# A change to a kernel

A Trainium2 kernel in raw Bass. Each change is traced through the code before it is run; then its result is given, and at the end why.

## The inputs

From the reference program:

~~~python
D_MODEL = 2048
BATCH = 1
SEQ = 256
DEPTH = 2
N_META = 16
N_A = DEPTH // 2
N_B = DEPTH - N_A
HG_KDIM = 128
HG_HEADS = D_MODEL // HG_KDIM
HG_FDIM = HG_HEADS * HG_KDIM
HG_VDIM = D_MODEL // HG_HEADS
CHUNK = 64
FOX_HEADS = 16
FOX_HDIM = D_MODEL // FOX_HEADS
Q_BLOCK = 128
EPS = 1e-6
MASK_VALUE = -1e30
DEPTH_2 = 1
D_MIX = D_MODEL
CONV_CH = D_MIX // 2
HEAD_DIM = 64
N_Q_HEADS = (D_MIX - CONV_CH) // HEAD_DIM
N_KV_HEADS = 2
GQA_GROUP = N_Q_HEADS // N_KV_HEADS
ATTN_CH = N_Q_HEADS * HEAD_DIM
KV_CH = N_KV_HEADS * HEAD_DIM
IN_COLS = 2 * CONV_CH + ATTN_CH + 2 * KV_CH
CONV_K = 31
WINDOW = 128
BLOCK = 128
ROT_DIM = HEAD_DIM // 4
ROPE_THETA = 500000.0
N_KEYS = 128
N_EXPERTS = N_KEYS * N_KEYS
PEER_HEADS = 8
PEER_KEY_DIM = 256
PEER_HALF = PEER_KEY_DIM // 2
PEER_TOPK = 16
PEER_CHUNK = 128
_drawn_inputs = setup_inputs
def setup_inputs(seed=0):
    out = dict(first_inputs(seed))
    for name, value in second_inputs(seed + 1).items():
        if name != "x":
            out[name + "_2"] = value
    return out
def setup_inputs(seed=0):
    import zlib
    import numpy as np
    out = dict(_drawn_inputs(seed))
    spreads = {}
    factors = {'gamma_lb': 3.989,
     'a_out_norm': 2.921,
     'kv_norm': 5.494,
     'fox_b_f': 3.08,
     'fox_k_norm': 7.097,
     'b_norm': 5.394,
     'b_q_norm': 7.122,
     'norm1_g_2': 9.299,
     'conv_ln_g_2': 28.96,
     'conv_ln_b_2': 30.04,
     'q_norm_g_2': 31.841,
     'k_norm_g_2': 32.836,
     'attn_sinks_2': 57.656,
     'norm2_g_2': 21.488,
     'b_in_2': 8.0,
     'conv_dw_b_2': 8.0}
    for name, (base, spread) in spreads.items():
        noise = np.random.default_rng([zlib.crc32(name.encode()), seed]).standard_normal(out[name].shape)
        drawn = base * np.exp(spread * noise) if base else spread * noise
        out[name] = __import__('jax').numpy.asarray(drawn.astype(out[name].dtype))
    for name, factor in factors.items():
        out[name] = (out[name] * factor).astype(out[name].dtype)
    return out
~~~

## The kernel

This version passes the check below. Parts that the changes do not touch are left out, as marked.

~~~python
from contextlib import ExitStack
import numpy as np
import concourse.bass as bass
from concourse import mybir
ALU = mybir.AluOpType
ACT = mybir.ActivationFunctionType
F32 = mybir.dt.float32
F32R = mybir.dt.float32r
BF16 = mybir.dt.bfloat16
U32 = mybir.dt.uint32
I32 = mybir.dt.int32
AX_X = mybir.AxisListType.X
P = 128
D = 2048
KT = D // P
META = 16
SEQ = 256
L = META + SEQ
# ... lines 19 to 24 left out
CONV_T = 8
# ... lines 26 to 31 left out
T_HGRN = 0
T_AOUT = T_HGRN + 4 * HEADS
T_KV = T_AOUT + KT
T_FORGET = T_KV + 2 * HEADS
T_QZ = T_FORGET + 1
T_BOUT = T_QZ + 2 * HEADS
T_CONV = T_BOUT + KT
CONV_AT = (0, 2, 4, 6, 10, 13, 16, 19)
T_SWK = T_CONV + 8
T_SWV = T_SWK + 1
Q_AT = (12, 15, 18, 21, 22, 23, 24, 25)
T_WOUT = T_CONV + 2 * CONV_T + 2 + len(Q_AT)
# ... lines 44 to 50 stand in the diff
N_UP = (SEG - EARLY, SEG)
UP_AT = (EARLY, 0)
# ... lines 53 to 56 left out
STEP = 8
N_ACT = 18
PARAMS = {}
# ... lines 60 to 67 left out
CONSTS = {}
# ... lines 69 to 79 left out
def constants():
    c = np.zeros((P, N_CONSTS), np.float32)
    def put(name, a):
        at, n = CONSTS[name]
# ... lines 84 to 90 left out
    for base in (0, HD):
# ... lines 92 to 114 left out
    k1, k2 = np.arange(META + P)[None, :], np.arange(L)[None, :]
# ... lines 116 to 125 left out
def static(v):
    return isinstance(v, int)
def need(eng, sem, value):
    if not static(value) or value > 0:
        eng.wait_ge(sem, value)
def within(i, n):
    return not static(i) or 0 <= i < n
class Chain:
    def __init__(self, eng, sem):
        self.eng, self.sem, self.base, self.n = eng, sem, 0, 0
    def link(self, ins):
        ins.then_inc(self.sem, 1)
        self.n += 1
        self.eng.wait_ge(self.sem, self.base + self.n)
# ... lines 140 to 149 left out
        self.base, self.n = total + (count - full - 1) * per, 0
# ... lines 151 to 154 left out
class Tile:
    def __init__(self, base, i, s, turn=4):
        self.q = (base + s) % 4
# ... lines 158 to 167 stand in the diff
def build(nc, hT_in, params_in, consts_in, masks_in, pos_in, keys_in, w_in, u_in, v_in, out):
    with ExitStack() as ctx:
        def sem(name):
            return ctx.enter_context(nc.semaphore(name))
        def tensor(stack, name, shape, dt=F32, **kw):
            return stack.enter_context(nc.sbuf_tensor(name, shape, dt, **kw))
# ... lines 174 to 177 left out
        e = Named()
        with ExitStack() as st:
# ... lines 180 to 185 stand in the diff
        raw = tensor(ctx, "raw", [P, 4, D])
        tensor(ctx, "gap", [P, P + 16])
# ... lines 188 to 195 stand in the diff
        bank = [ctx.enter_context(nc.psum_tensor(f"bank{i}", [P, 512], F32)) for i in range(4)]
        bank_pair = [ctx.enter_context(nc.psum_tensor(f"banks{i}", [P, 2, 512], F32)) for i in (4, 6)]
        bank += [pair[:, i, :] for pair in bank_pair for i in range(2)]
        g = Named()
        with ExitStack() as st:
            (g.qr, g.fr, g.vr, g.zr, g.qs, g.fg, g.kk, g.zs, g.sq_q, g.sq_f, g.sq_z, g.logf, g.cum, g.dmid, g.dlast,
             g.e_mid, g.e_nmid, g.e_cum, g.e_last, g.qi, g.ki, g.qe, g.ks, g.osq, g.lnv, g.rn, g.on, g.mm) = (
                tensor(st, "g_" + name, [P, L]) for name in ("qr", "fr", "vr", "zr", "qs", "fg", "kk", "zs", "sq_q",
                                                             "sq_f", "sq_z", "logf", "cum", "dmid", "dlast", "e_mid",
                                                             "e_nmid", "e_cum", "e_last", "qi", "ki", "qe", "ks",
                                                             "osq", "lnv", "rn", "on", "mm"))
# ... lines 207 to 216 left out
        with ExitStack() as st:
# ... lines 218 to 232 left out
            with ExitStack() as s2:
                (f.qr, f.qn, f.zr, f.zz, f.mm) = (
                    tensor(s2, "fq_" + name, [P, SEQ]) for name in ("qr", "qn", "zr", "zz", "mm"))
                f.qsq, f.zsig, f.qrn = sq2[:, 0, 0:SEQ], sq2[:, 1, 0:SEQ], root[:, 0:SEQ]
                f.vs = tensor(s2, "f_vs", [P, L])
                f.pr = tensor(s2, "f_pr", [P, MASK_F])
                f.pt = tensor(s2, "f_pt", [P, 4, P])
                f.v1 = tensor(s2, "f_v1", [P, P])
# ... lines 241 to 257 stand in the diff
            c.nsink = tensor(st, "c_nsink", [P, 16])
            c.eye = tensor(st, "c_eye", [P, P], BF16)
            c.band = tensor(st, "c_band", [P, MASK_S], BF16)
            c.cv = tensor(st, "c_cv", [P, CONV_T, SEQ])
            c.v = tensor(st, "c_v", [P, 2, P])
# ... lines 263 to 268 stand in the diff
        e.gates = tensor(ctx, "e_gates", [P, 3, SEQ, 2], BF16)
        e.iota = tensor(ctx, "e_iota", [P, SUBKEYS], BF16)
        SPREAD_BYTES = STEP * (SUBKEYS + 4 * SEG)
        with ExitStack() as st:
# ... lines 273 to 284 left out
        with ExitStack() as st:
# ... lines 286 to 299 left out
            r.cf = tensor(st, "r_cf", [P, 2, GROUPS * TOPK, 2], BF16)
# ... lines 301 to 307 stand in the diff
        def con(name, rows=P):
            at, n = CONSTS[name]
            return consts[0:rows, at:at + n]
        token_at = {nc.scalar: 0, nc.vector: 0, nc.gpsimd: 0}
        def lone(eng):
# ... lines 313 to 322 left out
        def at3(t, j, cols=slice(None)):
            return t[:, bass.ds(j, 1), cols]
# ... lines 325 to 333 left out
        w_lo_done = [sem("w_lo_done0"), sem("w_lo_done1")]
        halves_done = sem("halves_done")
        evacuated = sem("evacuated")
        x_hi_done = sem("x_hi_done")
        x_split = sem("x_split")
# ... lines 339 to 348 left out
        cols_all, cols_q = slice(0, L), slice(META, L)
        block = ctx.enter_context(nc.Block())
# ... lines 351 to 362 stand in the diff
            n = cols.stop - cols.start
            need(te, evacuated, t.n - 1 - skipped)
            ps = bank[t.q % 2][:, 0:n] if ps is None else ps
            for half in halves:
# ... lines 367 to 373 stand in the diff
                    te.matmul(ps, hi, x[0][:, kk, cols], start=(kk == 0), stop=False)
# ... lines 375 to 381 stand in the diff
                te.wait_ge(w_loaded[t.q], 16 * t.m + 16)
            ps = bank[t.q % 2][:, 0:n]
            for kk in pieces:
                last = te.matmul(ps, raw[:, t.q, kk * P:(kk + 1) * P], x[:, kk, 0:n], start=(kk == 0),
                                 stop=(kk == KT - 1))
                if kk % 8 == 7:
                    last.then_inc(halves_done, 1)
        def landed(eng, t):
            eng.wait_ge(halves_done, 2 * t.n + 2)
        def proj_ps(t, n):
            return bank[t.q % 2][:, 0:n]
        SUM = bank[2]
# ... lines 394 to 402 stand in the diff
            t = Tile(base, 0, tile)
# ... lines 404 to 406 left out
            for kk in kks:
                if kk % 8 == 0:
                    te.wait_ge(w_lo_done[kk // 8], t.k + 1)
                te.wait_ge(x_split, SPLITS[base] - KT + kk + 1)
                slot, k = (2 * t.q + kk // 8) % 4, kk % 8
# ... lines 412 to 415 left out
                if kk == 7 and tile == 0:
                    last.then_inc(halves_done, 1)
                if kk == KT - 1:
                    last.then_inc(halves_done, 1 + tile)
        SQ_BEFORE = {T_AOUT: 4, T_BOUT: 4 + 16, T_WOUT: 4 + 32}
        def out_tensor(te, ch, spec):
            base, x, cols, _, _, _ = spec
            n = cols.stop - cols.start
            if base not in FIRST:
                te.wait_ge(x_split, SPLITS[base])
# ... lines 426 to 434 left out
        def out_sum(te, base, n):
            te.wait_ge(sq_added, ADDED_BEFORE[base] + KT)
            te.wait_ge(root_done, {T_AOUT: 1, T_BOUT: 2, T_WOUT: 3}[base])
# ... lines 438 to 443 left out
        def out_scalar(act, ch, spec):
            base, _, cols, gain, y, _ = spec
            n = cols.stop - cols.start
            def body(i):
                for s in range(4):
                    j, t = out_steps(base, i, s)
                    if splits_next(base, j) and not split_before(base, j):
                        split_hi(act, t.next())
# ... lines 452 to 463 stand in the diff
                            .then_inc(sq_done, 1)
# ... lines 465 to 472 left out
        def out_vector(ve, ch, spec, halves):
            base, _, cols, gain, y, nroot = spec
            n = cols.stop - cols.start
            def body(i):
                for s in range(4):
                    j, t = out_steps(base, i, s)
                    if within(j - 1, KT):
                        ve.wait_ge(halves_done, 2 * t.n)
                        ve.tensor_tensor(at3(hT, j - 1, cols), one3(bank[(t.q + 3) % 4 % 2][:, 0:n]),
                                         at3(hT, j - 1, cols), ALU.add).then_inc(evacuated, 1)
# ... lines 483 to 489 stand in the diff
                                                ALU.mult, ALU.subtract).then_inc(x_split, 1)
                    if within(j - 1, KT):
# ... lines 492 to 496 left out
                            ins = ve.tensor_tensor(root[:, 0:n], root[:, 0:n], sq2[:, (s - 1) % 2, 0:n], ALU.add)
# ... lines 498 to 504 stand in the diff
        ROOT_AFTER = {T_AOUT: 2, T_BOUT: 3, T_WOUT: 4}
        def out_pool(po, ch, spec, halves):
# ... lines 507 to 538 left out
        def hgrn_tensor(te, ch):
# ... lines 540 to 547 left out
            def first_half(t, half):
                ps = bank[t.q % 2][:, 0:L]
                te.wait_ge(w_lo_done[half], t.k + 1)
                slot = (2 * t.q + half) % 4
                for k in range(8):
                    kk = half * 8 + k
                    te.wait_ge(x_split, kk + 1)
# ... lines 555 to 558 left out
                last.then_inc(halves_done, 1)
# ... lines 560 to 570 left out
            def body(h):
# ... lines 572 to 584 left out
                if within(p, HEADS):
# ... lines 586 to 589 left out
                    te.transpose(B_VT[0:META, 2 * P:3 * P], g.vr[:, 0:META], con("ident")).then_inc(vT_done, 1)
# ... lines 591 to 1142 left out
        def conv_tile(k, gate):
            return Tile(T_CONV + CONV_AT[k] + gate, 0, 0)
        def conv_gate(act, k):
            act.wait_ge(evacuated, conv_tile(k, 1).n + 1)
            need(act, hconv_done, k)
            act.activation(c.sg[:], c.gr[:], ACT.Sigmoid, bias=par("b_in", CONV_T + k)).then_inc(csig_done, 1)
        def conv_evac_a(ve, k):
            landed(ve, conv_tile(k, 0))
            ve.tensor_tensor(c.ar[:], proj_ps(conv_tile(k, 0), SEQ), rinv[:, 0:SEQ], ALU.mult).then_inc(evacuated, 1)
        def conv_evac_g(ve, k):
            landed(ve, conv_tile(k, 1))
            need(ve, csig_done, k)
            ve.tensor_tensor(c.gr[:], proj_ps(conv_tile(k, 1), SEQ), rinv[:, 0:SEQ], ALU.mult).then_inc(evacuated, 1)
        def conv_steps(ve, k, first, part=(0, 1)):
            j = k + 1
            if first:
# ... lines 1159 to 1161 left out
                ve.tensor_copy(c.wt[:, 0:TAPS], par("conv_w", (j - 1) * TAPS, TAPS)).then_inc(wt_set, 1)
# ... lines 1163 to 1171 left out
            if not first and 1 in part:
# ... lines 1173 to 1181 left out
                ve.tensor_tensor(at3(c.cv, j - 1), one3(c.acc[:]), one3(c.acc1[:]), ALU.add).then_inc(cv_done, 1)
# ... lines 1183 to 1194 left out
        def side_sum(po, j):
            po.wait_ge(side_products_done, j)
            for m, w in enumerate((4, 2, 1)):
                ins = po.tensor_tensor(c.side[:, 0:w, :], c.side[:, 0:w, :], c.side[:, w:2 * w, :], ALU.add)
                if w > 1:
                    ins.then_inc(side_step, 1)
                    po.wait_ge(side_step, 2 * (j - 1) + m + 1)
            ins.then_inc(side_done, 1)
# ... lines 1203 to 1215 left out
        half_p = (slice(0, HD), slice(HD, P))
        BLOCKS = (slice(0, P), slice(P, MASK_S))
        X_ORDER = (("att", 0), ("att", 1), ("att", 2), ("att", 3), ("att", 4), ("att", 5), ("conv", 0), ("conv", 2),
                   ("att", 6), ("conv", 4), ("conv", 6), ("att", 7))
        CONV_SPLIT_AT = {8: (0, 2), 9: (4, 6)}
# ... lines 1221 to 1227 stand in the diff
                    return at
        def q_tile(j):
            return Tile(T_CONV + Q_AT[j], 0, 0)
        def swa_sum(te, j):
# ... lines 1232 to 1235 left out
            te.matmul(PS_SUM, c.mask[:, MASK_S + P:TAB_S], c.qsq[:], start=True, stop=True).then_inc(S.q_sum, 1)
        def swa_rot(te, j):
            te.wait_ge(S.q_n, j + 1)
            te.matmul(PS_ROT, c.mask[:, MASK_S:MASK_S + P], c.qn[:], start=True, stop=True).then_inc(S.q_rot, 1)
# ... lines 1240 to 1251 left out
        def swa_transposes(te, j):
# ... lines 1253 to 1256 left out
            if j == FREE:
                te.wait_ge(S.rstd, 1)
            for hh in range(2):
                for n in range(3):
                    at = slice(n * P, (n + 1) * P)
                    last = te.transpose(PS_TR[:, hh, at], c.pr[:, hh, at], con("ident"))
            last.then_inc(S.tr, 1)
        def swa_out(te, j):
# ... lines 1265 to 1267 left out
            else:
                te.wait_ge(x_split, x_count("att", j - 1))
# ... lines 1270 to 1274 left out
        def wout_piece(te, tile, k0):
            t = Tile(T_WOUT, 0, tile)
            if k0 == 8:
                te.wait_ge(evacuated, t.n - 1)
                te.wait_ge(w_lo_done[0], t.k + 1)
                te.wait_ge(w_lo_done[1], t.k + 1)
# ... lines 1281 to 1287 stand in the diff
                last = te.matmul(ps, lo, xa[0][:, kk, 0:SEQ], start=False, stop=(kk == KT - 1))
            if k0 == KT - 2:
                last.then_inc(halves_done, 2)
        def conv_sums(te):
            te.wait_ge(cv_done, CONV_T)
# ... lines 1293 to 1295 left out
        def conv_squares(te):
            for m in range(2):
                te.wait_ge(S.csq, m + 1)
                for k in range(4 * m, 4 * m + 4):
# ... lines 1300 to 1309 stand in the diff
            te.wait_ge(xn1_done, KT // 2)
            project_conv(0, 0, range(0, 8))
            out_sum(te, T_BOUT, SEQ)
# ... lines 1313 to 1323 stand in the diff
            project_conv(IN_PRELUDE - 1, 0, range(8, 16))
            project_conv(IN_PRELUDE - 1, 1, range(0, 8))
# ... lines 1326 to 1374 left out
        def swa_scalar(act, ch):
# ... lines 1376 to 1395 stand in the diff
            for s in range(1, NQ + 2):
                j = s - 1
                if j < NQ:
                    act.wait_ge(evacuated, q_tile(j).n + 1)
                    need(act, S.q_sum, j)
                    need(act, S.q_n, j)
# ... lines 1402 to 1407 stand in the diff
                    need(act, S.o, j)
                    for hh in range(2):
                        last = act.activation(c.pt[:, hh, :], PS_TR[:, hh, :], ACT.Copy)
                    last.then_inc(S.trc, 1)
# ... lines 1412 to 1417 stand in the diff
                    for m in range(2):
                        act.activation(c.side[:, 4 * m:4 * m + 4, :], c.cv[:, 4 * m:4 * m + 4, :], ACT.Square)\
                            .then_inc(S.csq, 1)
                if s == FREE + 3:
                    act.wait_ge(S.scaled, 1)
                    for k in range(CONV_T):
                        ins = act.activation(c.side[:, k, :], c.cv[:, k, :], ACT.Sigmoid, bias=par("ln_b", k),
                                             scale=par("ln_g", k))
# ... lines 1426 to 1428 left out
                if s in CONV_SPLIT_AT:
                    for k in CONV_SPLIT_AT[s]:
                        act.wait_ge(S.cm, k // 2 + 1)
                        act.activation(xa[0][:, k:k + 2, 0:SEQ], c.cv[:, k:k + 2, :], ACT.Copy)\
                            .then_inc(x_hi_done, 2)
                if s in (5, 6):
                    split_hi(act, Tile(T_WOUT, 0, s - 5))
                if 0 <= j:
                    act.wait_ge(S.o, j + 1)
                    act.activation(xa[0][:, CONV_T + j, 0:SEQ], PS_O, ACT.Copy).then_inc(x_hi_done, 1)
# ... lines 1439 to 1449 left out
        def q_root(act, ch, j, with_conv):
# ... lines 1451 to 1455 left out
            act.activation(c.qrn[:], c.qrn[:], ACT.Exp, scale=-0.5).then_inc(S.q_rn, 1)
            if with_conv:
                act.activation(c.rstd[:], c.rstd[:], ACT.Exp, scale=-0.5).then_inc(S.rstd, 1)
        def swa_vector(ve, ch):
            def lo_att(j):
                ve.wait_ge(x_hi_done, x_count("att", j))
                ve.tensor_tensor(xa[1][:, CONV_T + j, 0:SEQ], PS_O, xa[0][:, CONV_T + j, 0:SEQ].bitcast(F32),
                                 ALU.subtract).then_inc(x_split, 1)
            def lo_conv(k):
                ve.wait_ge(x_hi_done, x_count("conv", k))
                ve.tensor_tensor(xa[1][:, k:k + 2, 0:SEQ], c.cv[:, k:k + 2, :],
                                 xa[0][:, k:k + 2, 0:SEQ].bitcast(F32), ALU.subtract).then_inc(x_split, 2)
# ... lines 1468 to 1486 left out
            ve.tensor_scalar(c.half[:], c.t1[:], 0.5, None, ALU.mult).then_inc(S.table, 1)
# ... lines 1488 to 1490 left out
            ve.tensor_scalar(c.nsink[:], par("sinks", 0, 16), -1.0, None, ALU.mult)
            ch.link(ve.tensor_scalar(c.wt[:, TAPS:TAPS + 1], par("swq_g"), HD ** -0.5, None, ALU.mult))
# ... lines 1493 to 1501 stand in the diff
            conv_steps(ve, IN_PRELUDE - 2, False)
            ve.wait_ge(S.table, 2)
            ch.link(ve.tensor_tensor(c.cos[:], c.cos[:], c.cos[:], ALU.mult))
            ch.link(ve.tensor_scalar(c.cos[:], c.cos[:], -2.0, 1.0, ALU.mult, ALU.add))
            landed(ve, Tile(T_SWV, 0, 0))
            ve.tensor_tensor(c.vr[:], proj_ps(Tile(T_SWV, 0, 0), SEQ), rinv[:, 0:SEQ], ALU.mult).then_inc(evacuated, 1)
            ve.wait_ge(S.k_rn, 1)
# ... lines 1509 to 1514 stand in the diff
            conv_steps(ve, IN_PRELUDE - 1, True)
            for s in range(1, NQ + 2):
                j = s - 1
                k = IN_PRELUDE - 1 + s
# ... lines 1519 to 1540 left out
                if s == FREE + 1:
                    ve.wait_ge(S.mean, 1)
                    ve.scalar_tensor_tensor(c.cv[:], one3(PS_MEAN).broadcast_to([P, CONV_T, SEQ]),
                                            -1.0 / (CONV_T * P), c.cv[:], ALU.mult, ALU.add).then_inc(S.cen, 1)
                j = s - 1
                if j < NQ:
                    ve.wait_ge(S.q_rn, j + 1)
                    need(ve, S.q_rot, j)
                    ve.scalar_tensor_tensor(c.qn[:], c.q1[:], c.wt[:, TAPS:TAPS + 1], c.qrn[:], ALU.mult, ALU.mult)\
                        .then_inc(S.q_n, 1)
# ... lines 1551 to 1556 stand in the diff
                    conv_evac_g(ve, k)
                if s in CONV_SPLIT_AT:
# ... lines 1559 to 1571 left out
                if s == FREE + 2:
                    ve.wait_ge(S.rstd, 1)
# ... lines 1574 to 1578 left out
        def both(ap, j):
            return ap.rearrange("p (h n) -> p h n", h=2)[:, :, j:j + 1].broadcast_to([P, 2, 2])
        def rotary(ve, ch, src, dst, done):
            ve.tensor_tensor(dst[:], src[:], c.cos[:], ALU.mult)
# ... lines 1583 to 1590 stand in the diff
        R = Named()
        (R.sub, R.top, R.soft) = (
            sem("r_" + name) for name in ("sub", "top", "soft"))
        B_SUB = (bank[3], bank[4])
        R_BANKS = (0, 1, 5, 6)
# ... lines 1596 to 1605 left out
        def route_tensor(te, ch):
            te.wait_ge(evacuated, T_PEERQ)
# ... lines 1608 to 1626 left out
        def keep(act, t, h, p):
# ... lines 1628 to 1630 left out
            act.activation(at3(e.coef, u), one3(e.hid[:, UP_KEPT[p] % 2, :]), ACT.Gelu).then_inc(kept, 1)
        def route_scalar(act, ch):
# ... lines 1633 to 1645 left out
            act.activation(e.gate[:], e.gate[:], ACT.Exp).then_inc(R.soft, 1)
        def route_vector(ve, ch):
# ... lines 1648 to 1715 left out
            ve.wait_ge(w_lo_done[0], T_PEERQ + 1 - NATIVE)
# ... lines 1717 to 1739 left out
        def top8(ve, ch, src, val, idx, tile=None):
            work = r.work[:, :, 0:src(0).shape[1]]
# ... lines 1742 to 1750 left out
        def next8(ve, ch, width, val, idx):
            work = r.work[:, :, 0:width]
# ... lines 1753 to 1768 left out
        STEPS = SEQ // STEP
# ... lines 1770 to 1777 left out
        def slots_scalar(act, ch):
# ... lines 1779 to 1783 left out
            act.activation(e.slot_gate, bank[4][:, 0:SEQ], ACT.Copy).then_inc(slots_in, 1)
# ... lines 1785 to 1789 left out
        STATIC_UP = 32
# ... lines 1791 to 1800 stand in the diff
            end = STATIC_UP if N_UP[g_] == STATIC_UP else STATIC_UP - 1
            plan, hid, act, gated = [], 0, 0, 0
            for j in range(end + 1):
# ... lines 1804 to 1815 left out
                rest = range(gated, j if j == end else gated)
# ... lines 1817 to 1820 left out
        def spread_step(te, g_, q):
            b, at = q % 2, q + g_ * STEPS
            te.wait_ge(cols_set, at + 1)
# ... lines 1824 to 1831 left out
        def up_project(te, t, ps):
            for half in range(2):
                te.wait_ge(w_lo_done[half], t.k + 1)
                slot = (2 * t.q + half) % 4
# ... lines 1836 to 1841 left out
                last.then_inc(halves_done, 1)
# ... lines 1843 to 1861 left out
        def spread_in_of(act, g_, q):
            first = EARLY if g_ == 0 else 0
            if g_ == 0:
                act.wait_ge(multiplied, q + 1)
            else:
                act.wait_ge(spread, q + g_ * STEPS + 1)
            act.activation(e.coef[:, first:SEG, q * STEP:(q + 1) * STEP],
                           S_BANKS[q % 2][:].rearrange("p (c e) -> p e c", c=STEP)[:, first:SEG, :], ACT.Copy)\
                .then_inc(spread_in, 1)
        def multiply_kept(ve, q):
            ve.wait_ge(spread, q + 1)
            if q == 0:
                ve.wait_ge(kept, EARLY)
            now = e.coef[:, 0:EARLY, q * STEP:(q + 1) * STEP]
            ve.tensor_tensor(now, S_BANKS[q % 2][:].rearrange("p (c e) -> p e c", c=STEP)[:, 0:EARLY, :], now,
                             ALU.mult).then_inc(multiplied, 1)
# ... lines 1878 to 1881 left out
        def first_hi(act, g_):
            act.wait_ge(coef_done, UP_BEFORE[g_] + 1)
            act.activation(e.coef_first[:], e.coef[:, 0, :], ACT.Copy).then_inc(coef_hi_done, 1)
# ... lines 1885 to 1888 left out
        def up_scalar(act, ch, g_):
            for j, (_, _, acts, _) in enumerate(up_plan(g_)):
# ... lines 1891 to 1894 left out
                if j < STATIC_UP and (g_ or j >= UP_FIRST[0]):
# ... lines 1896 to 1905 stand in the diff
                for s in range(4):
                    j, t = 4 * i + s, Tile(T_U[g_], i, s)
                    if within(j, N_UP[g_]):
                        split_hi(act, t.next())
# ... lines 1910 to 1919 left out
        def operands(ve, g_, q):
            b, at = q % 2, q + g_ * STEPS
# ... lines 1922 to 1927 left out
            ve.wait_ge(one_set, at + 1)
# ... lines 1929 to 1950 left out
        def hidden(ve, g_, j):
            t = Tile(T_U[g_], j // 4, j % 4)
            landed(ve, t)
            need(ve, gelu_done, j - 1 + UP_BEFORE[g_])
            ve.tensor_tensor(e.hid[:, j % 2, :], up_ps(t.q), rinv[:, 0:SEQ], ALU.mult).then_inc(evacuated, 1)
        def gated(ve, g_, j):
            ve.wait_ge(gelu_done, j + 1 + UP_BEFORE[g_])
            k = UP_AT[g_] + j
            ve.tensor_tensor(at3(e.coef, k), one3(e.act[:, j % N_ACT, :]), at3(e.coef, k), ALU.mult)\
# ... lines 1960 to 1967 stand in the diff
                for q in steps_of(g_, 0):
                    operands(ve, g_, q)
                flush(ve, g_ - 1)
# ... lines 1971 to 1984 stand in the diff
                    gated(ve, g_, k)
# ... lines 1986 to 1993 stand in the diff
                for k in rest:
# ... lines 1995 to 1997 left out
            def body(i):
                for s in range(4):
                    j, t = 4 * i + s, Tile(T_U[g_], i, s)
                    ve.wait_ge(halves_done, 2 * t.n)
# ... lines 2002 to 2018 left out
        def down_tensor(te, ch, g_):
            te.wait_ge(evacuated, T_V[g_] - g_ * SEG - 1)
            te.wait_ge(spread_in, STEPS * (g_ + 1))
            def body(i):
                for s in range(4):
# ... lines 2024 to 2028 left out
                    for half in range(2):
                        te.wait_ge(w_lo_done[half], t.k + 1)
                        slot = (2 * t.q + half) % 4
# ... lines 2032 to 2043 left out
                        if not (final and g_ == SEGS - 1):
                            last.then_inc(halves_done, 1)
            ch.run(body, 0, SEG // 4 - 1, 1)
        def down_scalar(act, ch, g_):
            def coef_hi(j, b):
                act.activation(one3(e.coef_hi[:, b, :]), at3(e.coef, j), ACT.Copy).then_inc(coef_hi_done, 1)
            act.wait_ge(coef_done, UP_BEFORE[g_] + N_UP[g_])
            def body(i):
                for s in range(4):
# ... lines 2053 to 2055 left out
                    if within(j + 1, SEG):
                        act.wait_ge(halves_done, 2 * t.n)
# ... lines 2058 to 2080 left out
        def flush(ve, g_):
            ve.wait_ge(halves_done, 2 * (T_V[g_] + SEG))
# ... lines 2083 to 2145 left out
        def _(act):
# ... lines 2147 to 2157 left out
            act.wait_ge(x_split, SPLITS[T_WOUT])
# ... lines 2159 to 2195 left out
def kernel(**inputs):
# ... lines 2197 to 2199 left out
    def cols(v):
# ... lines 2201 to 2218 left out
    first = [x for h in range(PEER_HEADS)
             for x in (pq[2 * h], u[4 * h], pq[2 * h + 1], u[4 * h + 1], u[4 * h + 2], u[4 * h + 3])]
# ... lines 2221 to 2227 stand in the diff
        np.stack(mixer), tiles(wo2),
        np.stack(first)])
    assert w_all.shape[0] == TILES
    pk = np.zeros((P, N_PARAMS), np.float32)
    def put(name, v):
        at, n = PARAMS[name]
# ... lines 2234 to 2268 left out
~~~

## The check

Each version is built for the chip and then run in the instruction-level simulator with its race detector on. The run must end, and the outputs must be finite and agree with the reference within bounds. A version can fail by a data race, a semaphore race, a deadlock, NaN or inf, wrong values, a read of memory that it has not written, or a refusal by the build. The simulator fills memory that was never written with NaN and refuses most reads of bytes that still belong to an earlier tile.

## Change 1, to the kernel above

~~~diff
--- before.py
+++ after.py
@@ -44,7 +44,8 @@
 T_PEERQ = T_WOUT + KT
 EARLY = 32
 TILES = T_PEERQ + 2 * PEER_HEADS + EARLY
-NATIVE = T_WOUT - T_CONV
+SPLIT_AT = (3, 5, 7, 8, 9, 11, 12, 14, 15, 17, 18, 20, 21)
+NATIVE = T_WOUT - T_CONV - len(SPLIT_AT)
 SUBKEYS = 128
 SEGS = 2
 SEG = SUBKEYS // SEGS
@@ -158,10 +159,18 @@
         self.m = i * (turn // 4) + (base + s) // 4
         self.n = 4 * self.m + self.q
         self.k = self.n - (NATIVE if base >= T_WOUT else 0)
+        self.w, self.free = self.q % 2, None
+        if T_CONV <= base < T_WOUT and base - T_CONV in SPLIT_AT:
+            at = SPLIT_AT.index(base - T_CONV)
+            self.k, self.w = T_CONV + at, at % 2
+            self.free = T_CONV + SPLIT_AT[at - 2] if at > 1 else T_CONV - 1 - at
+        if base == T_WOUT and static(i) and 4 * i + s < 2:
+            self.free = T_CONV + SPLIT_AT[4 * i + s - 2]
     def next(self):
         t = Tile.__new__(Tile)
-        t.k = T_CONV if static(self.n) and self.n == T_WOUT - 1 else self.k + 1
+        t.k = self.k + 1
         t.q = (self.q + 1) % 4
+        t.w, t.free = t.q % 2, None
         t.m = self.m + (self.q == 3)
         t.n = self.n + 1
         return t
@@ -180,6 +189,8 @@
             e.hid = tensor(st, "e_hid", [P, 2, SEQ])
         with ExitStack() as st:
             e.coef_hi = tensor(st, "e_coef_hi", [P, 2, SEQ], F32R)
+        with ExitStack() as st:
+            e.rest = tensor(st, "e_rest", [P, 2, SEQ])
         sq2 = tensor(ctx, "sq2", [P, 2, L])
         with ExitStack() as st:
             wlo = tensor(st, "wlo", [P, 4, D], F32R)
@@ -188,8 +199,6 @@
         token = tensor(ctx, "token", [P, 24])
         whi = tensor(ctx, "whi", [P, 4, D // 2], F32R)
         hT = tensor(ctx, "hT", [P, KT, L])
-        with ExitStack() as st:
-            xn1 = tensor(st, "xn1", [P, KT, SEQ])
         xb = (tensor(ctx, "xb_hi", [P, KT, L], F32R), tensor(ctx, "xb_lo", [P, KT, L], F32R))
         innermost = ExitStack()
         xa = (tensor(innermost, "xa_hi", [P, KT, L], F32R), tensor(innermost, "xa_lo", [P, KT, L], F32R))
@@ -241,17 +250,19 @@
                 f.pm = tensor(s2, "f_pm", [P, 3, P])
         c = Named()
         with ExitStack() as st:
-            (c.gr, c.ar, c.sg, c.kr, c.vr, c.v1, c.k1, c.qr, c.q1, c.qsq, c.qrn, c.qn, c.qf, c.t1,
-             c.half, c.cos, c.sin, c.rstd, c.ksq, c.krn) = (
-                tensor(st, "c_" + name, [P, SEQ]) for name in ("gr", "ar", "sg", "kr", "vr", "v1", "k1",
+            (c.gr, c.ar, c.sg, c.vr, c.v1, c.k1, c.qr, c.q1, c.qsq, c.qrn, c.qn, c.qf, c.t1,
+             c.half, c.cos, c.sin, c.rstd) = (
+                tensor(st, "c_" + name, [P, SEQ]) for name in ("gr", "ar", "sg", "vr", "v1", "k1",
                                                                "qr", "q1", "qsq", "qrn", "qn", "qf", "t1",
-                                                               "half", "cos", "sin", "rstd", "ksq", "krn"))
+                                                               "half", "cos", "sin", "rstd"))
             c.hc = tensor(st, "c_hc", [P, SEQ + TAPS - 1])
             c.acc = tensor(st, "c_acc", [P, SEQ])
             c.acc1 = tensor(st, "c_acc1", [P, SEQ])
             c.side = tensor(st, "c_side", [P, 8, SEQ])
             c.kn = tensor(st, "c_kn", [P, SEQ])
             c.kf = tensor(st, "c_kf", [P, SEQ])
+            with ExitStack() as s2:
+                (c.kr, c.ksq, c.krn) = (tensor(s2, "c_" + name, [P, SEQ]) for name in ("kr", "ksq", "krn"))
             c.pr = tensor(st, "c_pr", [P, 2, MASK_S])
             c.pt = tensor(st, "c_pt", [P, 2, MASK_S])
             c.wt = tensor(st, "c_wt", [P, TAPS + 1])
@@ -263,6 +274,7 @@
             c.mask = tensor(st, "c_mask", [P, TAB_S])
             c.stat = tensor(st, "c_stat", [P, 2, 16])
             c.posi = tensor(st, "c_posi", [P, SEQ], I32)
+            xn1 = tensor(st, "xn1", [P, KT, SEQ])
         innermost.close()
         e.slots = tensor(ctx, "e_slots", [P, 2, SEQ, 2], BF16)
         e.slot_gate = root[:, 0:SEQ]
@@ -301,7 +313,6 @@
             r.oh = tensor(st, "r_oh", [P, GROUPS * TOPK, TOPK], BF16)
             r.st = tensor(st, "r_st", [P, 2, GROUPS * PEER_HEADS])
             r.vals = tensor(st, "r_vals", [P, GROUPS, SLOTS])
-            e.rest = r.work
         def par(name, j=0, n=1, rows=P):
             at = PARAMS[name][0]
             return params[0:rows, bass.ds(at + j, n)]
@@ -351,12 +362,12 @@
         def split_hi(act, t):
             act.wait_ge(w_loaded[t.q], 16 * t.m + 16)
             for half in range(2):
-                need(act, halves_done, 2 * t.n + half - 3 if not static(t.n) or t.n not in RESUMED else 2 * T_CONV)
-                act.activation(whi[:, (2 * t.q + half) % 4, :], raw[:, t.q, half * 1024:(half + 1) * 1024],
+                need(act, halves_done, 2 * t.n + half - 3 if t.free is None else 2 * t.free + half + 1)
+                act.activation(whi[:, 2 * t.w + half, :], raw[:, t.q, half * 1024:(half + 1) * 1024],
                                ACT.Copy).then_inc(w_hi_done, 1)
         def split_lo(eng, t, half):
             eng.wait_ge(w_hi_done, 2 * t.k + half + 1)
-            slot, at = (2 * t.q + half) % 4, slice(half * 1024, (half + 1) * 1024)
+            slot, at = 2 * t.w + half, slice(half * 1024, (half + 1) * 1024)
             eng.tensor_tensor(wlo[:, t.q, at], raw[:, t.q, at], whi[:, slot, :].bitcast(F32),
                               ALU.subtract).then_inc(w_lo_done[half], 1)
         def project(te, t, x, cols, skipped=0, ps=None, halves=(0, 1)):
@@ -367,7 +378,7 @@
                 te.wait_ge(w_lo_done[half], t.k + 1)
                 if static(t.n) and t.n in FIRST:
                     te.wait_ge(x_split, SPLITS[t.n] - (8 if half == 0 else 0))
-                slot = (2 * t.q + half) % 4
+                slot = 2 * t.w + half
                 for k in range(8):
                     kk = half * 8 + k
                     hi, lo = whi[:, slot, k * P:(k + 1) * P], wlo[:, t.q, kk * P:(kk + 1) * P]
@@ -375,7 +386,6 @@
                     te.matmul(ps, hi, x[1][:, kk, cols], start=False, stop=False)
                     last = te.matmul(ps, lo, x[0][:, kk, cols], start=False, stop=(kk == KT - 1))
                 last.then_inc(halves_done, 1)
-        RESUMED = (T_WOUT, T_WOUT + 1)
         def project_fp32(te, t, x, n, pieces=range(KT)):
             if pieces[0] == 0:
                 te.wait_ge(evacuated, t.n - 1)
@@ -394,9 +404,9 @@
         def out_steps(base, i, s):
             j = 4 * i + s
             return j, Tile(base, i, s)
-        OUT = ((T_AOUT, xb, cols_all, "kv_norm", xa, 1), (T_BOUT, xa, cols_q, "norm1", xn1, 3),
+        OUT = ((T_AOUT, xb, cols_all, "kv_norm", xa, 1), (T_BOUT, xa, cols_q, "norm1", xb, 3),
                (T_WOUT, xa, cols_q, "norm2", xb, 4))
-        SPLITS = {T_HGRN: 16, T_AOUT: 32, T_KV: 48, T_QZ: 64, T_BOUT: 80, T_WOUT: 96, T_PEERQ: 112}
+        SPLITS = {T_HGRN: 16, T_AOUT: 32, T_KV: 48, T_QZ: 64, T_BOUT: 80, T_CONV: 96, T_WOUT: 112, T_PEERQ: 128}
         FIRST = (T_AOUT, T_KV, T_QZ, T_BOUT, T_PEERQ)
         def out_piece(te, base, tile, kks):
             x, n = (xb, L) if base == T_AOUT else (xa, SEQ)
@@ -452,12 +462,11 @@
                     if within(j - 1, KT):
                         act.wait_ge(evacuated, t.n)
                         lone(act)
+                        act.activation(at3(y[0], j - 1, slice(0, n)), at3(hT, j - 1, cols), ACT.Copy,
+                                       scale=par(gain, j - 1)).then_inc(x_hi_done, 1)
                         if base == T_BOUT:
-                            act.activation(at3(y, j - 1), at3(hT, j - 1, cols), ACT.Copy, scale=par(gain, j - 1))\
+                            act.activation(at3(xn1, j - 1), at3(hT, j - 1, cols), ACT.Copy, scale=par(gain, j - 1))\
                                 .then_inc(xn1_done, 1)
-                        else:
-                            act.activation(at3(y[0], j - 1, slice(0, n)), at3(hT, j - 1, cols), ACT.Copy,
-                                           scale=par(gain, j - 1)).then_inc(x_hi_done, 1)
                         need(act, sq_added, ADDED_BEFORE[base] + j - 2)
                         lone(act)
                         act.activation(one3(sq2[:, (s - 1) % 2, 0:n]), at3(hT, j - 1, cols), ACT.Square)\
@@ -483,7 +492,7 @@
                     if splits_next(base, j) and not split_before(base, j):
                         for half in halves:
                             split_lo(ve, t.next(), half)
-                    if within(j - 1, KT) and base != T_BOUT:
+                    if within(j - 1, KT):
                         ve.wait_ge(x_hi_done, SPLITS[base] + j)
                         ve.scalar_tensor_tensor(at3(y[1], j - 1, slice(0, n)), at3(hT, j - 1, cols),
                                                 par(gain, j - 1), at3(y[0], j - 1, slice(0, n)).bitcast(F32),
@@ -498,7 +507,7 @@
                         ins.then_inc(sq_added, 1)
                     if static(j) and j == KT:
                         break
-            ve.wait_ge(w_lo_done[0], base + 1 if base < T_WOUT else T_CONV + 2)
+            ve.wait_ge(w_lo_done[0], base + 1 if base < T_WOUT else T_WOUT + 2 - NATIVE)
             ch.run(body, 1, 3, 2)
             ve.wait_ge(root_done, ROOT_AFTER[base])
             ve.reciprocal(rinv[:, 0:n], root[:, 0:n]).then_inc(rinv_done, 1)
@@ -1221,7 +1230,7 @@
         IN_PRELUDE = 5
         FREE = CONV_T - IN_PRELUDE + 1
         def x_count(kind, k):
-            at = SPLITS[T_BOUT]
+            at = SPLITS[T_CONV]
             for what in X_ORDER:
                 at += 2 if what[0] == "conv" else 1
                 if what == (kind, k):
@@ -1281,7 +1290,7 @@
             te.wait_ge(x_split, x_count("att", k0 - 7) if k0 >= 8 else x_count("conv", k0))
             ps = bank[t.q % 2][:, 0:SEQ]
             for kk in (k0, k0 + 1):
-                slot, k = (2 * t.q + kk // 8) % 4, kk % 8
+                slot, k = 2 * t.w + kk // 8, kk % 8
                 hi, lo = whi[:, slot, k * P:(k + 1) * P], wlo[:, t.q, kk * P:(kk + 1) * P]
                 te.matmul(ps, hi, xa[0][:, kk, 0:SEQ], start=(kk == 8), stop=False)
                 te.matmul(ps, hi, xa[1][:, kk, 0:SEQ], start=False, stop=False)
@@ -1300,10 +1309,15 @@
                     last = te.matmul(PS_VAR, con("ones"), c.side[:, k, :], start=(k == 0), stop=(k == CONV_T - 1))
             last.then_inc(S.var, 1)
         def swa_tensor(te, ch):
+            def project_any(t, pieces):
+                if t.free is None:
+                    project_fp32(te, t, xn1, SEQ, pieces)
+                else:
+                    project(te, t, xb, slice(0, SEQ), halves=range(pieces[0] // 8, pieces[-1] // 8 + 1))
             def project_q(j, pieces):
-                project_fp32(te, q_tile(j), xn1, SEQ, pieces)
+                project_any(q_tile(j), pieces)
             def project_conv(k, gate, pieces=range(KT)):
-                project_fp32(te, conv_tile(k, gate), xn1, SEQ, pieces)
+                project_any(conv_tile(k, gate), pieces)
             def wout_pieces(*which):
                 for tile, k0 in which:
                     wout_piece(te, tile, k0)
@@ -1313,11 +1327,12 @@
             te.wait_ge(xn1_done, KT)
             project_conv(0, 0, range(8, 16))
             project_conv(0, 1)
+            te.wait_ge(x_split, SPLITS[T_CONV])
             for k in range(1, IN_PRELUDE - 1):
                 project_conv(k, 0)
                 project_conv(k, 1)
-            project_fp32(te, Tile(T_SWK, 0, 0), xn1, SEQ)
-            project_fp32(te, Tile(T_SWV, 0, 0), xn1, SEQ)
+            project_any(Tile(T_SWK, 0, 0), range(KT))
+            project_any(Tile(T_SWV, 0, 0), range(KT))
             project_conv(IN_PRELUDE - 1, 0, range(0, 8))
             te.wait_ge(S.k_bias, 1)
             te.matmul(PS_SUM, c.mask[:, MASK_S + P:TAB_S], c.ksq[:], start=True, stop=True).then_inc(S.k_sum, 1)
@@ -1376,20 +1391,30 @@
             act.wait_ge(S.table, 1)
             act.activation(c.sin[:], c.t1[:], ACT.Sin)
             act.activation(c.cos[:], c.half[:], ACT.Sin).then_inc(S.table, 1)
+            split_hi(act, conv_tile(1, 1))
             for k in range(IN_PRELUDE - 1):
+                if k == IN_PRELUDE - 2:
+                    split_hi(act, Tile(T_SWV, 0, 0))
                 conv_gate(act, k)
                 side_products(act, k + 1)
+                if k < IN_PRELUDE - 3:
+                    split_hi(act, conv_tile(k + 2, 1))
+                if k == IN_PRELUDE - 3:
+                    split_hi(act, Tile(T_SWK, 0, 0))
             act.wait_ge(evacuated, T_SWK + 1)
             act.activation(c.ksq[:], c.kr[:], ACT.Square, bias=par("b_in", 24))
             act.activation(c.k1[:], c.kr[:], ACT.Identity, bias=par("b_in", 24)).then_inc(S.k_bias, 1)
+            split_hi(act, conv_tile(IN_PRELUDE - 1, 1))
             act.wait_ge(evacuated, T_SWV + 1)
             act.activation(c.v1[:], c.vr[:], ACT.Identity, bias=par("b_in", 25)).then_inc(S.v_bias, 1)
+            split_hi(act, q_tile(0))
             root_tables(act)
             act.wait_ge(S.k_sum, 1)
             ch.link(act.activation(c.krn[:], PS_SUM, ACT.Ln, bias=con("eps"), scale=1.0 / HD))
             act.activation(c.krn[:], c.krn[:], ACT.Exp, scale=-0.5).then_inc(S.k_rn, 1)
             conv_gate(act, IN_PRELUDE - 1)
             root_tables(act)
+            split_hi(act, conv_tile(IN_PRELUDE, 1))
             side_products(act, IN_PRELUDE)
             act.wait_ge(S.v_tr, 1)
             act.activation(c.v[:], PS_V.rearrange("p (a b) -> p a b", a=2), ACT.Copy).then_inc(S.v_copy, 1)
@@ -1402,6 +1427,8 @@
                     act.activation(c.qsq[:], c.qr[:], ACT.Square, bias=par("b_in", 16 + j))
                     act.activation(c.q1[:], c.qr[:], ACT.Identity, bias=par("b_in", 16 + j)).then_inc(S.q_bias, 1)
                     q_root(act, ch, j, s == FREE + 2)
+                if s < FREE:
+                    split_hi(act, q_tile(s))
                 j = s - 2
                 if 0 <= j:
                     act.wait_ge(S.tr, j + 1)
@@ -1412,6 +1439,8 @@
                 if s < FREE:
                     conv_gate(act, IN_PRELUDE - 1 + s)
                     root_tables(act)
+                    if s < FREE - 1:
+                        split_hi(act, conv_tile(IN_PRELUDE + s, 1))
                 if s == FREE + 1:
                     act.wait_ge(S.cen, 1)
                     act.wait_ge(acc1_done, CONV_T)
@@ -1493,9 +1522,13 @@
             ve.wait_ge(rinv_done, 2)
             for k in range(IN_PRELUDE - 1):
                 conv_evac_a(ve, k)
+                if k == IN_PRELUDE - 2:
+                    split_lo(ve, Tile(T_SWK, 0, 0), 0)
                 if k > 0:
                     conv_steps(ve, k - 1, False)
                 conv_evac_g(ve, k)
+                if k == IN_PRELUDE - 2:
+                    split_lo(ve, Tile(T_SWV, 0, 0), 0)
                 conv_steps(ve, k, True)
             landed(ve, Tile(T_SWK, 0, 0))
             ve.tensor_tensor(c.kr[:], proj_ps(Tile(T_SWK, 0, 0), SEQ), rinv[:, 0:SEQ], ALU.mult).then_inc(evacuated, 1)
@@ -1509,6 +1542,7 @@
             ve.scalar_tensor_tensor(c.kn[:], c.k1[:], par("swk_g"), c.krn[:], ALU.mult, ALU.mult)\
                 .then_inc(S.k_n, 1)
             conv_evac_a(ve, IN_PRELUDE - 1)
+            split_lo(ve, q_tile(0), 0)
             ve.wait_ge(S.k_rot, 1)
             rotary(ve, ch, c.kn, c.kf, S.k_f)
             conv_evac_g(ve, IN_PRELUDE - 1)
@@ -1551,6 +1585,8 @@
                     ve.wait_ge(S.q_rot, j + 1)
                     need(ve, S.sc, j)
                     rotary(ve, ch, c.qn, c.qf, S.q_f)
+                if s < FREE:
+                    split_lo(ve, q_tile(s), 0)
                 if s == FREE:
                     conv_steps(ve, k - 1, False, (1,))
                 if s < FREE:
@@ -1583,8 +1619,24 @@
             ch.link(ve.tensor_tensor(c.t1[:], PS_ROT, c.sin[:], ALU.mult))
             ve.tensor_tensor(dst[:], dst[:], c.t1[:], ALU.add).then_inc(done, 1)
         def swa_pool(po, ch):
-            for k in range(CONV_T):
+            def both(t):
+                split_lo(po, t, 0)
+                split_lo(po, t, 1)
+            both(conv_tile(1, 1))
+            for k in range(IN_PRELUDE - 2):
                 side_sum(po, k + 1)
+                if k < IN_PRELUDE - 3:
+                    both(conv_tile(k + 2, 1))
+            split_lo(po, Tile(T_SWK, 0, 0), 1)
+            split_lo(po, Tile(T_SWV, 0, 0), 1)
+            side_sum(po, IN_PRELUDE - 1)
+            both(conv_tile(IN_PRELUDE - 1, 1))
+            split_lo(po, q_tile(0), 1)
+            for k in range(IN_PRELUDE, CONV_T):
+                side_sum(po, k)
+                both(conv_tile(k, 1))
+                split_lo(po, q_tile(k - IN_PRELUDE + 1), 1)
+            side_sum(po, CONV_T)
             for tile in range(2):
                 for half in range(2):
                     split_lo(po, Tile(T_WOUT, 0, tile), half)
@@ -1791,10 +1843,9 @@
         def up_ps(q):
             return bank[U_BANKS[q % 4]][:, 0:SEQ]
         UP_FIRST = (3, 0)
-        HIDDEN_FIRST = 2
         def steps_of(g_, j):
             k = j - UP_FIRST[g_]
-            upto = lambda k: min((8 * k + (0, 4)[g_]) // 5, STEPS)
+            upto = lambda k: min((8 * k + 4) // 5, STEPS)
             return range(upto(k), upto(k + 1)) if k >= 0 else ()
         def up_plan(g_):
             last = max(j for j in range(STATIC_UP) if steps_of(g_, j))
@@ -1896,10 +1947,10 @@
                     split_hi(act, Tile(T_U[g_], j // 4, j % 4).next())
                 if j == 0 and g_:
                     act.wait_ge(coef_split, SEG * g_)
-                for q in steps_of(g_, j - 1):
-                    spread_in_of(act, g_, q)
                 for k in acts:
                     gelu(act, g_, k)
+                for q in steps_of(g_, j):
+                    spread_in_of(act, g_, q)
             if N_UP[g_] == STATIC_UP:
                 return
             def body(i):
@@ -1960,8 +2011,6 @@
                 .then_inc(coef_done, 1)
         def up_vector(ve, ch, g_):
             if g_ == 0:
-                for k in range(HIDDEN_FIRST):
-                    hidden(ve, g_, k)
                 gate_parts(ve, ch)
                 ve.wait_ge(w_lo_done[1], T_U[0] + UP_FIRST[0] + 1 - NATIVE)
             else:
@@ -1971,14 +2020,14 @@
             last = max(j for j in range(STATIC_UP) if steps_of(g_, j))
             for j, (gates, hids, _, rest) in enumerate(up_plan(g_)):
                 steps = steps_of(g_, j)
+                if g_ == 0:
+                    for q in steps_of(g_, j - 1):
+                        multiply_kept(ve, q)
                 if j or g_ == 0:
                     for q in steps[:1]:
                         operands(ve, g_, q)
                 if j < STATIC_UP and (g_ or j >= UP_FIRST[0]):
                     both_lo(ve, Tile(T_U[g_], j // 4, j % 4).next())
-                if g_ == 0:
-                    for q in steps_of(g_, j - 1):
-                        multiply_kept(ve, q)
                 if j == last + 1:
                     ve.wait_ge(spread_in, STEPS * (g_ + 1))
                 for k in gates:
@@ -1986,8 +2035,7 @@
                 if j == N_UP[g_]:
                     first_lo(ve, g_)
                 for k in hids:
-                    if g_ or k >= HIDDEN_FIRST:
-                        hidden(ve, g_, k)
+                    hidden(ve, g_, k)
                 if j or g_ == 0:
                     for q in steps[1:]:
                         operands(ve, g_, q)
@@ -2221,7 +2269,7 @@
     ct, kvt2, qt = interleave(tiles(w2[:, :C]), tiles(w2[:, C:2 * C])), tiles(w2[:, 3 * C:]), tiles(q_w)
     at = {**{x + i: ct[2 * k + i] for k, x in enumerate(CONV_AT) for i in range(2)},
           **{T_SWK - T_CONV + i: kvt2[i] for i in range(2)}, **{x: qt[j] for j, x in enumerate(Q_AT)}}
-    mixer = [at[i] for i in range(NATIVE)]
+    mixer = [at[i] for i in range(T_WOUT - T_CONV)]
     w_all = np.concatenate([
         interleave(w_a[:16], w_a[16:32], w_a[32:48], w_a[48:]), tiles(a["a_w_out"][0]),
         interleave(kvt[:16], kvt[16:]), tiles(forget), interleave(bt[:16], bt[16:]), tiles(a["b_w_out"][0]),
~~~

### Trace

1. Hunks in order.
- Constants: `SPLIT_AT` (13 entries); `NATIVE` drops from 26 to 13.
- `Tile`: new `k`, `w` and `free`; `next()` loses its special case.
- `e.rest` gets its own overlay [P,2,SEQ]. `xn1` moves to the end of the `c` scope. `c.kr`, `c.ksq`, `c.krn` overlay `c.pr`.
- `split_hi`, `split_lo`, `project`, `wout_piece`: `whi` slot by `t.w`, release by `t.free`.
- `OUT`/`SPLITS`: T_BOUT writes both `xb` and `xn1`; `x_split` targets shift by 16.
- `out_scalar`/`out_vector`: T_BOUT now also makes `xb[0]`, `xb[1]`; new guard value `T_WOUT + 2 - NATIVE`.
- `swa_tensor`: `project_any`. `swa_scalar`, `swa_vector`, `swa_pool`: `split_hi` and `split_lo` for 13 tiles, raising `w_hi_done` and `w_lo_done`.
- Up phase: `HIDDEN_FIRST` removed, `steps_of` formula changed, spread and multiply reordered.
- Host: `mixer` uses `range(T_WOUT - T_CONV)`.

2. Tile numbers relative to T_CONV. Gates are `CONV_AT[k]+1`: 1, 3, 5, 7, 11, 14, 17, 20. SWK is 8, SWV is 9, and q0..q3 are 12, 15, 18, 21. `SPLIT_AT` therefore holds gates 1..7, SWK, SWV and q0..q3. With 16 heads T_CONV = 161 and T_WOUT = 187. Split `k` runs 161..173, and T_WOUT starts at 187 - 13 = 174. The numbering is continuous. `mixer` still has 26 entries, as needed.

3. Do the `whi` slots collide? at=0 has w=0 and waits for tile 160 (q=0, w=0). at=1 has w=1 and waits for tile 159 (q=3, w=1). Later entries wait for `SPLIT_AT[at-2]`, of the same parity. T_WOUT has q=3, w=1, and frees entry 20 (at=11, w=1). T_WOUT+1 has w=0 and frees entry 21 (at=12, w=0). The wait `2 * t.free + half + 1` is that tile's half completion. This closes.

4. Is the ACT order of `split_hi` the `k` order? Before the loop: 3. k=0: 5. k=1: 7. k=2: 8. k=3: 9. Then 11, 12, 14; s=1: 15, 17; s=2: 18, 20; s=3: 21. It matches, so `w_hi_done` counts are right with one incrementing engine.

5. `x_split`: T_BOUT adds 16, giving 80 → 96, and the mixer gives 112. The tensor engine waits `SPLITS[T_CONV]` = 96 before tile 3. `x_count` starts from 96. Closed. `project` adds one to `halves_done` per half, as `project_fp32` did. Printed partial calls cover whole halves; the `project_q` calls are left out.

6. Now `w_lo_done[0]`, which both Pool and Vector increment here. The tensor engine waits `w_lo_done[half]` >= `t.k + 1`, so each increment must be ordered in `k`. Earlier handoffs are guarded by lines such as `ve.wait_ge(w_lo_done[0], ...)` in `out_vector`. Are the new ones ordered?

7. Handoff gate 3 (k=163, Pool) to SWK (k=164, Vector). Pool runs `both(conv_tile(3, 1))` at k=1 after `side_sum(po, 2)`. Vector runs `split_lo(ve, Tile(T_SWK, 0, 0), 0)` at k=3, right after `conv_evac_a(ve, 3)`. Vector's waits are `landed` of tile 6 and `w_hi_done` >= 2*164+1 = 329. Tile 6 is fp32 and comes before tile 7, so its completion needs no split of tile 7. The 329th hi increment comes from ACT after `halves_done` of tile 5, and ACT never waits for `w_lo_done` there. A wait on `side_done` 2 covers only Pool work before the split. The bodies of `side_products` and the first part of `conv_steps` are left out; a wait in them for Pool's third sum would order this pair. This pair stays conditional.

8. Handoff SWV (k=165, Vector) to gate 4 (k=166, Pool). ACT splits gate 4's hi after `act.wait_ge(evacuated, T_SWK + 1)`. Vector evacuates SWK after `split_lo(ve, Tile(T_SWV, 0, 0), 0)`. On Vector's in-order queue the sequence holds, and Pool waits for `w_hi_done`. Closed.

9. Handoff gate 4 (k=166, Pool) to q0 (k=167, Vector). Pool runs `side_sum(po, IN_PRELUDE - 1)`, then `both(conv_tile(IN_PRELUDE - 1, 1))`. Its next sum is `side_sum(po, 5)`, whose products ACT makes only after `conv_gate(act, 4)`. That gate waits for `evacuated` of tile 11, which Vector performs after its q0 split. So no side-sum wait can order the pair here. Vector runs `split_lo(ve, q_tile(0), 0)` after `conv_evac_a(ve, 4)`, with these waits:
- `landed` of tile 10, both halves. The tensor engine issues `project_conv(4, 0, range(8, 16))` before `project_conv(4, 1, range(0, 8))`, so tile 11's lo wait comes after.
- `S.k_rn`, reached from tile 8's evacuation, `S.k_bias` and `S.k_sum`, all before tile 11.
- `w_hi_done` >= 335. q0's hi needs `free` = tile 9 and `evacuated` of SWV. Neither involves Pool's lo of tile 11.

10. Values: after SWV `w_lo_done[0]` is 166. The tensor engine waits for 167 for tile 11's first half. Pool's gate-4 increment or Vector's q0 increment can supply it. If Vector's comes first, the matmul reads `wlo` slot (161+11)%4 = 0 while Pool may still be writing it. Pool usually wins in time, since gate 4's hi comes earlier, but no wait enforces it. This is a wait that different increments can meet.

11. Half 1 is incremented by Pool alone in this phase, in `k` order: closed. The Pool-to-Vector pairs for q1..q3 depend on unseen tensor ordering. The T_WOUT tiles are Pool's, and `T_WOUT + 2 - NATIVE` = 176 is exactly both of them; closed.

12. Memory. `c.kr`, `c.ksq`, `c.krn` are last read for `S.k_n`. `c.pr` is first written by query softmax, after scores that need `kf`. Closed. `xn1` lies 16 KiB above `xa` instead of below it; the total of the scope cannot be formed. `e.rest` is private beside `e.hid` overlays in an fp32 shape; its users are left out.

13. Up phase. `upto` with +4 gives step 0 at k=0 and 32 by k=20; `multiply_kept` precedes the next `operands`, and ACT drains spreads of step j after its geluing. The lines shown give no cycle; the plan's interior is left out.

14. Weighing: numbering, slot release and input counts are sound. The q0 handoff on `w_lo_done[0]` has no printed ordering and the SWK one probably has none either. Both are met in the mixer, before any output. Values would likely come out right on the simulated timing, so the forecast is that the race detector reports a semaphore race.

Verdict before the run: it fails with a semaphore race (chance of passing: 24 in 100).

### Result

The version failed with a semaphore race.

~~~text
SemaphoreRace: DVE (I-17801) increments semaphore 113:w_lo_done0 from 164 to 165 and is not ordered after PE (I-3883)'s wait for it >= 164, which can be met by Pool (I-21489) (incremented it to 164) and also by this update: on hardware the wait may pass after either.
~~~

## Trying a fix

Steps 7 and 14 left this pair doubtful: Pool's 164 is gate 3, DVE's 165 is `T_SWK`, and PE waits for gate 3. Every DVE half 0 that follows Pool's needs a wait for the tile's `k`: `T_SWK`, q0 as in step 9, and q1 to q3.

~~~diff
--- before.py
+++ after.py
@@ -1524,4 +1524,5 @@
                 conv_evac_a(ve, k)
                 if k == IN_PRELUDE - 2:
+                    ve.wait_ge(w_lo_done[0], Tile(T_SWK, 0, 0).k)
                     split_lo(ve, Tile(T_SWK, 0, 0), 0)
                 if k > 0:
@@ -1543,4 +1544,5 @@
                 .then_inc(S.k_n, 1)
             conv_evac_a(ve, IN_PRELUDE - 1)
+            ve.wait_ge(w_lo_done[0], q_tile(0).k)
             split_lo(ve, q_tile(0), 0)
             ve.wait_ge(S.k_rot, 1)
@@ -1587,4 +1589,5 @@
                     rotary(ve, ch, c.qn, c.qf, S.q_f)
                 if s < FREE:
+                    ve.wait_ge(w_lo_done[0], q_tile(s).k)
                     split_lo(ve, q_tile(s), 0)
                 if s == FREE:
~~~

Waits for 164, 167, 169, 171 and 173 put each Vector increment after the Pool increments that PE counts. Vector must soon wait for each same gate in `conv_evac_g` anyway, and Pool's gate work needs nothing from the split being delayed, so a deadlock is unlikely. No count or allocation changes. The main risk is a second fault hidden later, in the mixer's left-out waits or the reordered up phase. Chance of passing: 66 in 100.

The patched version passed the check.

The pass confirms that the build and the race detector accept all five waits and that the run ends; the version was not run on a chip. The patch cures the fault by ordering the increments. The cause says "Every DVE half 0 that follows Pool's needs a wait": for q1 to q3 that is not shown, because the PE order rests on left-out lines. Vector gives up some freedom to split before Pool, and no hunk was tested alone.

## Why change 1 failed

The rule, which the message implies and the code bears out, is that a counting wait stands for its tile only if no later tile's increment can meet it instead: each later increment has to be ordered after the wait, or after the increments that the wait counts.

On hardware the result could be wrong: `conv_tile(3, 1)` reads `wlo` slot (161+7)%4 = 0, which Pool might not have finished. No run shown here produced a wrong result.

Before change 1 the mixer tiles used `project_fp32`, with no `w_lo_done` wait, and only the two T_WOUT tiles were split, by Pool.

The trace in hindsight. Step 9 decided the forecast on the q0 pair. Step 7 had the reported SWK pair but left it "conditional" on the left-out bodies of `side_products` and `conv_steps`; the message settles that no order existed.

The q0 race follows from printed lines but was not run separately; the patched version closes it with a wait for `q_tile(0).k`.

False steps: 12, "`e.rest` is private": its stack closes at once, so it likely shares bytes with `e.hid`, `e.coef_hi` and `sq2`. Also 12, "`xn1` lies 16 KiB above `xa`": 16 KiB is its size, and it follows at least 17 KiB of `c` tensors.

The softmax writes in 12 and the q1 to q3 order in 11 rested on left-out lines.

To carry over. When a change lets two engines increment one counting semaphore in alternation, check at each handoff that the later increment is ordered, directly or through a chain of waits, after the earlier one or after the wait that counts it. A wait for a separate input count, here `w_hi_done`, does not by itself order them; it does so only where that input count itself follows the earlier increment, as in step 8.
